# A change to a kernel

A Trainium2 kernel in Tile. Each change is traced through the code before it is run; then its result is given, and at the end why.

## The reference

~~~python
import math
import jax, jax.numpy as jnp
from jax import lax
import numpy as np
D_MODEL = 1024
BATCH = 1
SEQ = 512
DEPTH = 2
DEC_BATCH = 8
DEC_SEQ = 4
PAST_LEN = 4096
PAGE_SIZE = 128
N_RET_HEADS = 4
HD_QK = 128
HD_V = 256
D_RET_QK = N_RET_HEADS * HD_QK
D_RET_V = N_RET_HEADS * HD_V
D_CONV = 1024
CONV_W = 3
D_FF = 2816
CHUNK = 128
ROPE_BASE = 10000.0
NORM_EPS = 1e-6
N_NORMS = 6
IN_SIZES = (D_RET_QK, D_RET_QK, D_RET_V, D_RET_V, D_CONV, D_CONV, D_CONV, 2 * D_MODEL)
N_IN = sum(IN_SIZES)
kernel_name = "retention_shortconv_gated_hybrid_step"
def rmsnorm(x, g):
    xf = x.astype(jnp.float32)
    y = xf * lax.rsqrt(jnp.mean(xf * xf, axis=-1, keepdims=True) + NORM_EPS)
    return (y * g.astype(jnp.float32)).astype(x.dtype)
def head_rmsnorm(x):
    xf = x.astype(jnp.float32)
    return (xf * lax.rsqrt(jnp.mean(xf * xf, axis=-1, keepdims=True) + NORM_EPS)).astype(x.dtype)
def swiglu(x, w_up, w_down):
    gate, up = jnp.split(x @ w_up, 2, axis=-1)
    return (jax.nn.silu(gate) * up) @ w_down
def rotary(x, pos):
    d = x.shape[-1]
    half = d // 2
    inv_freq = ROPE_BASE ** (-(jnp.arange(half, dtype=jnp.float32) * 2.0 / d))
    ang = pos.astype(jnp.float32)[:, None] * inv_freq[None, :]
    cos = jnp.cos(ang)[None, :, None, :]
    sin = jnp.sin(ang)[None, :, None, :]
    xf = x.astype(jnp.float32)
    x1, x2 = xf[..., :half], xf[..., half:]
    return jnp.concatenate([x1 * cos - x2 * sin, x2 * cos + x1 * sin], axis=-1).astype(x.dtype)
def log_gammas():
    gam = 1.0 - jnp.exp(jnp.linspace(math.log(1.0 / 32), math.log(1.0 / 512), N_RET_HEADS, dtype=jnp.float32))
    return jnp.log(gam)
def retention(q, k, v, s0):
    B, T, H, _ = q.shape
    C = math.gcd(T, CHUNK)
    n = T // C
    lg = log_gammas()
    idx = jnp.arange(C, dtype=jnp.float32)
    diff = idx[:, None] - idx[None, :]
    dmat = jnp.where(diff[None] >= 0, jnp.exp(jnp.maximum(diff, 0.0)[None] * lg[:, None, None]), 0.0)
    xi = jnp.exp((idx[:, None] + 1.0) * lg[None, :])[None, :, :, None]
    zeta = jnp.exp((C - 1.0 - idx)[:, None] * lg[None, :])[None, :, :, None]
    g_chunk = jnp.exp(C * lg)[None, :, None, None]
    def to_chunks(t):
        return t.astype(jnp.float32).reshape(B, n, C, H, t.shape[-1]).transpose(1, 0, 2, 3, 4)
    def step(s, blk):
        qc, kc, vc = blk
        scores = jnp.einsum('bihd,bjhd->bhij', qc, kc) * dmat[None]
        inner = jnp.einsum('bhij,bjhe->bihe', scores, vc)
        cross = jnp.einsum('bihd,bhde->bihe', qc, s) * xi
        s_new = g_chunk * s + jnp.einsum('bjhd,bjhe->bhde', kc * zeta, vc)
        return s_new, inner + cross
    s_fin, o = lax.scan(step, s0.astype(jnp.float32), (to_chunks(q), to_chunks(k), to_chunks(v)))
    o = o.transpose(1, 0, 2, 3, 4).reshape(B, T, H, HD_V)
    return o.astype(v.dtype), s_fin.astype(s0.dtype)
def short_conv(a, buf, w):
    T = a.shape[1]
    full = jnp.concatenate([buf.astype(a.dtype), a], axis=1)
    z = sum(w[i] * full[:, i:i + T] for i in range(CONV_W))
    return z, full[:, -(CONV_W - 1):]
def mixer(u, pos, s0, buf0, w_in, conv_w, w_ret_out, w_conv_out, w_o):
    B, T, _ = u.shape
    proj = u @ w_in
    cuts = [int(c) for c in np.cumsum(IN_SIZES)[:-1]]
    q, k, v, g, bg, cg, xc, gates = jnp.split(proj, cuts, axis=-1)
    q = rotary(q.reshape(B, T, N_RET_HEADS, HD_QK), pos)
    k = rotary(k.reshape(B, T, N_RET_HEADS, HD_QK), pos) * (HD_QK ** -0.5)
    v = v.reshape(B, T, N_RET_HEADS, HD_V)
    o, s_new = retention(q, k, v, s0)
    o = head_rmsnorm(o).reshape(B, T, D_RET_V)
    o_ret = (jax.nn.silu(g) * o) @ w_ret_out
    z, buf_new = short_conv(cg * xc, buf0, conv_w)
    o_conv = (bg * z) @ w_conv_out
    gate_r, gate_c = jnp.split(jax.nn.sigmoid(gates), 2, axis=-1)
    merged = gate_r * o_ret + gate_c * o_conv
    return merged @ w_o, s_new, buf_new
def layer(x, pos, s0, buf0, norms, w_ffn1_up, w_ffn1_down, w_in, conv_w, w_ret_out, w_conv_out, w_o,
          w_ffn2_up, w_ffn2_down):
    h = x + 0.5 * rmsnorm(swiglu(rmsnorm(x, norms[0]), w_ffn1_up, w_ffn1_down), norms[1])
    m, s_new, buf_new = mixer(rmsnorm(h, norms[2]), pos, s0, buf0, w_in, conv_w, w_ret_out, w_conv_out, w_o)
    h = h + rmsnorm(m, norms[3])
    h = h + 0.5 * rmsnorm(swiglu(rmsnorm(h, norms[4]), w_ffn2_up, w_ffn2_down), norms[5])
    return h, s_new, buf_new
def setup_inputs(seed: int = 0) -> dict:
    key = jax.random.key(seed)
    ks = jax.random.split(key, 16)
    f32 = jnp.float32
    def nrm(k, shape, scale):
        return jax.random.normal(k, shape, f32) * scale
    return {
        "x_prompt": nrm(ks[0], (BATCH, SEQ, D_MODEL), 1.0),
        "x_sample": nrm(ks[1], (DEC_BATCH, DEC_SEQ, D_MODEL), 1.0),
        "state_ret": nrm(ks[2], (DEPTH, DEC_BATCH, N_RET_HEADS, HD_QK, HD_V), 1.0),
        "state_conv": nrm(ks[3], (DEPTH, DEC_BATCH, CONV_W - 1, D_CONV), 0.5),
        "norms": 1.0 + nrm(ks[4], (DEPTH, N_NORMS, D_MODEL), 0.05),
        "w_ffn1_up": nrm(ks[5], (DEPTH, D_MODEL, 2 * D_FF), D_MODEL ** -0.5),
        "w_ffn1_down": nrm(ks[6], (DEPTH, D_FF, D_MODEL), D_FF ** -0.5),
        "w_in": nrm(ks[7], (DEPTH, D_MODEL, N_IN), D_MODEL ** -0.5),
        "conv_w": nrm(ks[8], (DEPTH, CONV_W, D_CONV), CONV_W ** -0.5),
        "w_ret_out": nrm(ks[9], (DEPTH, D_RET_V, D_MODEL), D_RET_V ** -0.5),
        "w_conv_out": nrm(ks[10], (DEPTH, D_CONV, D_MODEL), D_CONV ** -0.5),
        "w_o": nrm(ks[11], (DEPTH, D_MODEL, D_MODEL), D_MODEL ** -0.5),
        "w_ffn2_up": nrm(ks[12], (DEPTH, D_MODEL, 2 * D_FF), D_MODEL ** -0.5),
        "w_ffn2_down": nrm(ks[13], (DEPTH, D_FF, D_MODEL), D_FF ** -0.5),
    }
def reference(x_prompt, x_sample, state_ret, state_conv, norms, w_ffn1_up, w_ffn1_down, w_in, conv_w,
              w_ret_out, w_conv_out, w_o, w_ffn2_up, w_ffn2_down):
    pos_p = jnp.arange(SEQ, dtype=jnp.int32)
    pos_s = PAST_LEN + jnp.arange(DEC_SEQ, dtype=jnp.int32)
    yp, ys = x_prompt, x_sample
    sp_list, bp_list, ss_list, bs_list = [], [], [], []
    for l in range(DEPTH):
        params = (norms[l], w_ffn1_up[l], w_ffn1_down[l], w_in[l], conv_w[l], w_ret_out[l], w_conv_out[l],
                  w_o[l], w_ffn2_up[l], w_ffn2_down[l])
        s0_p = jnp.zeros((BATCH, N_RET_HEADS, HD_QK, HD_V), x_prompt.dtype)
        b0_p = jnp.zeros((BATCH, CONV_W - 1, D_CONV), x_prompt.dtype)
        yp, sp, bp = layer(yp, pos_p, s0_p, b0_p, *params)
        ys, ss, bs = layer(ys, pos_s, state_ret[l], state_conv[l], *params)
        sp_list.append(sp); bp_list.append(bp); ss_list.append(ss); bs_list.append(bs)
    ret_state_prompt = jnp.stack(sp_list)
    conv_state_prompt = jnp.stack(bp_list)
    ret_state_sample = jnp.stack(ss_list)
    conv_state_sample = jnp.stack(bs_list)
    return (yp, ys, ret_state_prompt, conv_state_prompt, ret_state_sample, conv_state_sample)
_drawn_inputs = setup_inputs
def setup_inputs(seed=0):
    import zlib
    import numpy as np
    out = dict(_drawn_inputs(seed))
    spreads = {}
    factors = {}
    for name, (base, spread) in spreads.items():
        noise = np.random.default_rng([zlib.crc32(name.encode()), seed]).standard_normal(out[name].shape)
        drawn = base * np.exp(spread * noise) if base else spread * noise
        out[name] = __import__('jax').numpy.asarray(drawn.astype(out[name].dtype))
    for name, factor in factors.items():
        out[name] = (out[name] * factor).astype(out[name].dtype)
    return out
~~~

## The kernel

This version passes the check below. Parts that the changes do not touch are left out, as marked.

~~~python
import math
from contextlib import ExitStack
import numpy as np
import concourse.bass as bass
import concourse.tile as tile
from concourse import mybir
F32 = mybir.dt.float32
F32R = mybir.dt.float32r
AF = mybir.ActivationFunctionType
ALU = mybir.AluOpType
DM = 1024
SEQ = 512
# ... lines 13 to 16 left out
NT = SEQ + NS
HALF = NT // 2
# ... lines 19 to 21 left out
DV = 256
DFF = 2816
P = 128
KT = DM // P
FT = DFF // P
PARTS = [(0, 8), (8, 15), (15, 22)]
EPS = 1e-6
QK_SCALE = DQK ** -0.5
C_COS, C_SIN, C_XI, C_DM = 0, 544, 1088, 1600
C_ID, C_SEL = 2112, 2240
C_ZETA, C_ZS, C_MS, C_MB, C_NEG = 2368, 2372, 2388, 2516, 2524
C_END = 2528
I_Q, I_K, I_V, I_G, I_BG, I_CG, I_XC, I_GR, I_GC = 0, 4, 8, 16, 24, 32, 40, 48, 56
RAW_BUFS = 3
HL_BUFS = 6
LOOK = 4
U_BUFS = 47
# ... lines 39 to 49 stand in the diff
    gam = np.float32(1.0) - np.exp(lin.astype(np.float64)).astype(np.float32)
    return np.log(gam.astype(np.float64)).astype(np.float32)
def f32exp(x):
    return np.exp(x.astype(np.float32).astype(np.float64)).astype(np.float32)
def constant_table():
    c = np.zeros((P, C_END), np.float32)
    half = DQK // 2
    inv = np.power(np.float32(10000.0), -(np.arange(half, dtype=np.float32) * np.float32(2.0) / np.float32(DQK)))
    pos = np.concatenate([np.arange(SEQ), np.tile(PAST + np.arange(TS), NB)]).astype(np.float32)
    ang = (pos[:, None] * inv[None, :].astype(np.float32)).astype(np.float32).astype(np.float64)
    cos, sin = np.cos(ang).astype(np.float32).T, np.sin(ang).astype(np.float32).T
    c[:half, C_COS:C_COS + NT] = cos
    c[half:, C_COS:C_COS + NT] = cos
    c[:half, C_SIN:C_SIN + NT] = sin
    c[half:, C_SIN:C_SIN + NT] = -sin
    lg = log_gammas()
# ... lines 66 to 84 left out
class Job:
    def __init__(self, w, mv, evac, before=None, after=None):
        self.w, self.mv, self.evac, self.before, self.after = w, mv, evac, before, after
class Trunk:
    def __init__(self, ctx, tc, a):
# ... lines 90 to 93 left out
        self.wp = ctx.enter_context(tc.tile_pool(name="wts", bufs=1))
        self.pp = ctx.enter_context(tc.tile_pool(name="psum", bufs=1, space=bass.MemoryType.PSUM))
        self.uid = 0
        self.jobs = []
        self.n_loaded = self.n_prepped = 0
        self.raw, self.hl = {}, {}
# ... lines 100 to 106 left out
    def t(self, s, dt=F32):
        return self.tp.tile([P, HALF], dt, tag="t", name=self.name(s))
    def ps(self):
        return self.pp.tile([P, 512], F32, tag="mm", bufs=4, name=self.name("mm"))
    def misc(self):
        return self.pp.tile([P, 512], F32, tag="misc", bufs=4, name=self.name("misc"))
    def c(self, at, n, rows=P):
        return self.const[:rows, at:at + n]
    def hs(self, half):
        return slice(half * HALF, (half + 1) * HALF)
    def load(self, upto):
        while self.n_loaded < min(upto, len(self.jobs)):
            w = self.jobs[self.n_loaded].w
            n = w.shape[1]
            r = self.wp.tile([P, 1024], F32, tag="raw", bufs=RAW_BUFS, name=self.name("raw"))
            self.nc.sync.dma_start(out=r[:, :n], in_=w)
            self.raw[self.n_loaded] = (r, n)
            self.n_loaded += 1
    def prep_hi(self):
        i = self.n_prepped
        self.load(i + 1)
        r, n = self.raw.pop(i)
        hi = self.wp.tile([P, 1024], F32R, tag="whi", bufs=HL_BUFS, name=self.name("whi"))
        lo = self.wp.tile([P, 1024], F32R, tag="wlo", bufs=HL_BUFS, name=self.name("wlo"))
        self.nc.scalar.activation(out=hi[:, :n], in_=r[:, :n], func=AF.Copy)
        self.hl[i] = (hi, lo)
        self.n_prepped += 1
        def prep_lo(eng):
            eng.tensor_tensor(out=lo[:, :n], in0=r[:, :n], in1=hi[:, :n].bitcast(F32), op=ALU.subtract)
            self.load(i + 1 + RAW_BUFS)
        return prep_lo
    def prep(self, upto):
        while self.n_prepped < min(upto, len(self.jobs)):
            self.prep_hi()(self.nc.vector)
    def mm(self, ps, w, x, start, stop):
        self.nc.tensor.matmul(out=ps[:, :HALF], lhsT=w, rhs=x, start=start, stop=stop)
    def step(self, i, k, nk, mv, banks):
        hi, lo = self.hl[i]
        ks = slice(k * P, (k + 1) * P)
        xh, xl = mv
        for half, ps in banks:
            self.mm(ps, hi[:, ks], xh[:, self.hs(half)], k == 0, False)
            self.mm(ps, hi[:, ks], xl[:, self.hs(half)], False, False)
        for half, ps in banks:
            self.mm(ps, lo[:, ks], xh[:, self.hs(half)], False, k == nk - 1)
        self.clock += 3 * len(banks) * 0.1157
    def run(self, i):
        j = self.jobs[i]
        self.prep(i + 1 + LOOK)
        if j.before:
            j.before()
        mv = j.mv()
        banks = [(0, self.ps()), (1, self.ps())]
        for k, m in enumerate(mv):
            self.step(i, k, len(mv), m, banks)
            self.tick()
        for half, ps in banks:
            self.evac(j, half, ps)
        if j.after:
            j.after()
    def evac(self, j, half, ps):
        rest = j.evac(half, ps)
        if rest:
            rest()
    def tick(self, drain=False):
        while self.side and (drain or self.clock - self.side_at >= self.side[0][0]):
            self.side.pop(0)[1]()
    def square_sum(self, acc, half, src, f, later=None):
        nc = self.nc
        if f == 0:
            nc.scalar.activation(out=acc[:, self.hs(half)], in_=src, func=AF.Square)
# ... lines 178 to 180 left out
        a = acc[:, self.hs(half)]
        if f < KT - 1:
            nc.gpsimd.tensor_tensor(out=a, in0=a, in1=q, op=ALU.add)
            return
        def last():
            nc.vector.scalar_tensor_tensor(out=a, in0=q, scalar=EPS * DM / P, in1=a, op0=ALU.add, op1=ALU.add)
        if later is None:
            last()
        else:
            later.append(last)
    def urgent(self):
        return self.tc.high_priority(offset=URGENT)
    def rstd(self, acc, half, out, d):
        nc = self.nc
        ps = self.misc()
        nc.tensor.matmul(out=ps[:, :HALF], lhsT=self.ones, rhs=acc[:, self.hs(half)], start=True, stop=True)
        self.clock += 0.457
        y, q = self.t("y0"), self.t("yq")
        with self.urgent():
            nc.scalar.activation(out=y, in_=ps[:, :HALF], func=AF.Abs_reciprocal_sqrt, scale=1.0 / d)
            nc.scalar.activation(out=q, in_=y, func=AF.Square)
            nc.vector.scalar_tensor_tensor(out=q, in0=ps[:, :HALF], scalar=-0.5 / d, in1=q, op0=ALU.mult, op1=ALU.mult)
            nc.vector.scalar_tensor_tensor(out=out[:, self.hs(half)], in0=q, scalar=1.5, in1=y, op0=ALU.add, op1=ALU.mult)
    def split(self, hi, lo, x, sl):
        self.nc.scalar.activation(out=hi[:, sl], in_=x[:, sl], func=AF.Copy)
        self.nc.vector.tensor_tensor(out=lo[:, sl], in0=x[:, sl], in1=hi[:, sl].bitcast(F32), op=ALU.subtract)
    def gain(self, l, n, f):
        return self.par[:, (l * 6 + n) * KT + f:(l * 6 + n) * KT + f + 1]
    def ffn_jobs(self, ph):
# ... lines 210 to 212 left out
        jobs = []
        ph["y"] = {}
        for pi, (p0, p1) in enumerate(PARTS):
            hh = {}
            def pair(i, hh=hh):
                st = {}
                def mv():
                    return list(zip(ph["xh"], ph["xl"]))
                def ev_gate(half, ps):
                    g = st[half] = self.t("sg")
                    nc.vector.tensor_tensor(out=g, in0=ps[:, :HALF], in1=ph["r"][:, self.hs(half)], op=ALU.mult)
                    return lambda: nc.scalar.activation(out=g, in_=g, func=AF.Silu)
                def ev_up(half, ps):
                    if half == 0:
                        hh[i] = (self.u("hh", F32R), self.u("hl", F32R))
                    s = self.hs(half)
                    t = self.t("tu")
                    nc.vector.tensor_tensor(out=t, in0=ps[:, :HALF], in1=ph["r"][:, s], op=ALU.mult)
                    hi, lo = hh[i]
                    def rest():
                        nc.vector.tensor_tensor(out=t, in0=t, in1=st[half], op=ALU.mult)
                        nc.scalar.activation(out=hi[:, s], in_=t, func=AF.Copy)
                        nc.vector.tensor_tensor(out=lo[:, s], in0=t, in1=hi[:, s].bitcast(F32), op=ALU.subtract)
                    return rest
                return [Job(up[l, n, i], mv, ev_gate), Job(up[l, n, FT + i], mv, ev_up)]
            for i in range(p0, p1):
                jobs += pair(i)
            def dn(m, pi=pi, p0=p0, p1=p1, hh=hh):
                last = pi == len(PARTS) - 1
                def mv():
                    return [hh[i] for i in range(p0, p1)]
                def ev(half, ps):
                    s = self.hs(half)
                    if pi == 0:
                        if half == 0:
                            ph["y"][m] = self.u("y")
                        nc.scalar.activation(out=ph["y"][m][:, s], in_=ps[:, :HALF], func=AF.Copy)
                    else:
                        y = ph["y"][m][:, s]
                        nc.vector.tensor_tensor(out=y, in0=ps[:, :HALF], in1=y, op=ALU.add)
                        if last:
                            self.y_stats(ph, m, half)
                return Job(down[l, n, m, :, p0 * P:p1 * P], mv, ev)
            jobs += [dn(m) for m in range(KT)]
        return jobs
    def y_stats(self, ph, m, half):
        if m == 0 and half == 0:
            ph["yacc"] = self.u("yacc")
        later = ph.setdefault("last", []) if half else None
        self.square_sum(ph["yacc"], half, ph["y"][m][:, self.hs(half)], m, later)
    def mix_jobs(self, ph):
# ... lines 264 to 266 left out
        jobs = []
# ... lines 268 to 270 left out
        def mv():
            return list(zip(ph["xh"], ph["xl"]))
        def rot(half, ps, dst, s):
# ... lines 274 to 277 left out
            nc.vector.scalar_tensor_tensor(out=d, in0=ps[:, :HALF], scalar=s, in1=cr[:, sl], op0=ALU.mult, op1=ALU.mult)
            for o, i in ((slice(64, 128), slice(0, 64)), (slice(0, 64), slice(64, 128))):
                nc.vector.scalar_tensor_tensor(out=t[o, :], in0=ps[i, :HALF], scalar=s, in1=sr[i, sl],
                                               op0=ALU.mult, op1=ALU.mult)
            nc.vector.tensor_tensor(out=d, in0=d, in1=t, op=ALU.add)
        def head(h):
# ... lines 284 to 292 left out
            def ev_v(e):
                def ev(half, ps):
                    if half == 0:
                        st["v"][e] = self.u("v")
                    s = self.hs(half)
                    nc.vector.tensor_tensor(out=st["v"][e][:, s], in0=ps[:, :HALF], in1=ph["r"][:, s], op=ALU.mult)
                return ev
            def ev_g(e):
                def ev(half, ps):
                    if half == 0:
                        st["sg"][e] = self.u("sg")
                    s = self.hs(half)
                    g = st["sg"][e][:, s]
                    nc.vector.tensor_tensor(out=g, in0=ps[:, :HALF], in1=ph["r"][:, s], op=ALU.mult)
                    nc.scalar.activation(out=g, in_=g, func=AF.Silu)
                return ev
# ... lines 309 to 311 left out
            return [Job(w[l, I_Q + h], mv, ev_q), Job(w[l, I_K + h], mv, ev_k),
                    Job(w[l, I_V + 2 * h], mv, ev_v(0)), Job(w[l, I_V + 2 * h + 1], mv, ev_v(1)),
                    Job(w[l, I_G + 2 * h], mv, ev_g(0)), Job(w[l, I_G + 2 * h + 1], mv, ev_g(1), after=go)]
        def conv(f):
            st = {}
            def ev_cg(half, ps):
                t = st[half] = self.t("cg")
                nc.vector.tensor_tensor(out=t, in0=ps[:, :HALF], in1=ph["r2"][:, self.hs(half)], op=ALU.mult)
            def ev_xc(half, ps):
                if half == 0:
                    A = st["A"] = self.u("A")
                    S = st["S"] = self.tp.tile([P, NB, 6], F32, tag="as", bufs=2, name=self.name("as"))
                    nc.gpsimd.memset(A[:, 0:2], 0.0)
                    nc.gpsimd.tensor_copy(S[:, :, 0:2], ph["sc"][:, f])
                A, S = st["A"], st["S"]
                t = st[half]
                n = HALF if half == 0 else SEQ - HALF
                nc.vector.tensor_tensor(out=A[:, 2 + half * HALF:2 + half * HALF + n], in0=ps[:, :n], in1=t[:, :n],
                                        op=ALU.mult)
                if half == 1:
                    nc.vector.tensor_tensor(out=S[:, :, 2:6], in0=ps[:, n:HALF].rearrange("p (b j) -> p b j", j=TS),
                                            in1=t[:, n:HALF].rearrange("p (b j) -> p b j", j=TS), op=ALU.mult)
                    z = st["z"] = self.u("z")
                    zs = z[:, SEQ:NT].rearrange("p (b j) -> p b j", j=TS)
                    cw = [self.cw[:, (l * 3 + i) * KT + f:(l * 3 + i) * KT + f + 1] for i in range(3)]
                    nc.scalar.activation(out=z[:, :SEQ], in_=A[:, 0:SEQ], func=AF.Copy, scale=cw[0])
                    nc.scalar.activation(out=zs, in_=S[:, :, 0:4], func=AF.Copy, scale=cw[0])
                    for i in (1, 2):
                        nc.vector.scalar_tensor_tensor(out=z[:, :SEQ], in0=A[:, i:i + SEQ], scalar=cw[i],
# ... lines 341 to 343 left out
                    nc.gpsimd.tensor_copy(ph["cs"][:, f, 0:2], A[:, SEQ:SEQ + 2])
                    nc.gpsimd.tensor_copy(ph["cs"][:, f, 2:18].rearrange("p (b j) -> p b j", j=2), S[:, :, 4:6])
            def ev_bg(half, ps):
                s = self.hs(half)
                t = self.t("bg")
                nc.vector.tensor_tensor(out=t, in0=ps[:, :HALF], in1=ph["r"][:, s], op=ALU.mult)
# ... lines 350 to 354 left out
            return [Job(w[l, I_CG + f], mv, ev_cg), Job(w[l, I_XC + f], mv, ev_xc), Job(w[l, I_BG + f], mv, ev_bg)]
        def split_bz(f):
            bzhl[f] = (self.u("bh", F32R), self.u("bl", F32R))
            self.split(*bzhl[f], bz.pop(f), slice(0, NT))
        def split_ret(f):
            rhl[f] = (self.u("rh", F32R), self.u("rl", F32R))
            self.split(*rhl[f], ret.pop(f), slice(0, NT))
        def out_pair(m, wi, wo, hl, last):
            st = {}
            def ev_gate(half, ps):
# ... lines 365 to 368 left out
                nc.vector.tensor_tensor(out=g, in0=ps[:, :HALF], in1=ph["r"][:, s], op=ALU.mult)
                nc.scalar.activation(out=g, in_=g, func=AF.Sigmoid)
            def ev_out(half, ps):
                s = self.hs(half)
                g = st["g"][:, s]
                nc.vector.tensor_tensor(out=g, in0=ps[:, :HALF], in1=g, op=ALU.mult)
                if not last:
                    rm[m] = st["g"]
                    return
                if half == 0 and (m < 3 or m == KT - 1):
# ... lines 379 to 384 left out
            return [Job(w[l, wi + m], mv, ev_gate), Job(wo[l, m], lambda: [hl[f] for f in range(KT)], ev_out)]
# ... lines 386 to 388 left out
        def ready_ret():
            self.tick(drain=True)
            for f in range(KT):
# ... lines 392 to 395 left out
        def ready_merged():
            for m in range(3, KT - 1):
                mhl[m] = (self.u("mh", F32R), self.u("ml", F32R))
                self.split(*mhl[m], rm.pop(m), slice(0, NT))
        def wo(m):
            def ev(half, ps):
                if half == 0:
                    ph["y"][m] = self.u("y")
                nc.scalar.activation(out=ph["y"][m][:, self.hs(half)], in_=ps[:, :HALF], func=AF.Copy)
                self.y_stats(ph, m, half)
            return Job(a["w_o"][l, m], lambda: [mhl[f] for f in range(KT)], ev)
        def out_states():
            nc.gpsimd.dma_start(out=a["conv_out"][l], in_=ph["cs"])
        for h in range(NH):
            jobs += head(h)
        first = len(jobs)
        for f in range(3):
            jobs += conv(f)
        jobs[first].before = square_r
        first = len(jobs)
        for m in range(KT):
            jobs += out_pair(m, I_GR, a["w_ret_out"], rhl, False)
        jobs[first].before = ready_ret
        first = len(jobs)
        for f in range(3, KT):
            jobs += conv(f)
        jobs[first].before = ready_conv
        jobs[-1].after = out_states
        for m in range(KT):
            jobs += out_pair(m, I_GC, a["w_conv_out"], bzhl, True)
        jobs[-1].before = ready_merged
        jobs += [wo(m) for m in range(KT)]
        return jobs
    def mix_start(self, ph):
        nc, l = self.nc, ph["l"]
        ph["cosr"], ph["sinr"] = self.u("cosr"), self.u("sinr")
        ph["sc"] = self.tp.tile([P, KT, NB, 2], F32, tag="sc", bufs=1, name=self.name("sc"))
        ph["cs"] = self.tp.tile([P, KT, 18], F32, tag="cs", bufs=1, name=self.name("cs"))
        nc.gpsimd.dma_start(out=ph["sc"], in_=self.a["state_conv"][l])
    def mix_tables(self, ph, half):
        nc, s = self.nc, self.hs(half)
        r = ph["r"][:, s]
        nc.vector.tensor_tensor(out=ph["cosr"][:, s], in0=r, in1=self.c(C_COS, NT)[:, s], op=ALU.mult)
        nc.vector.tensor_tensor(out=ph["sinr"][:, s], in0=r, in1=self.c(C_SIN, NT)[:, s], op=ALU.mult)
    def retention(self, ph, st):
# ... lines 441 to 446 left out
        S = slice(SEQ, NT)
# ... lines 448 to 450 left out
        def every_b(at):
            return self.c(at, TS).unsqueeze(1).to_broadcast([P, NB, TS])
# ... lines 453 to 458 left out
        nc.vector.tensor_tensor(out=k4[:, :, 1], in0=kb, in1=k4[:, :, 0].bitcast(F32), op=ALU.subtract)
        for e in range(2):
# ... lines 461 to 463 left out
            nc.vector.tensor_tensor(out=v4[:, 1], in0=vb, in1=v4[:, 0].bitcast(F32), op=ALU.subtract)
# ... lines 465 to 470 left out
        nc.vector.tensor_tensor(out=qm[:, :, NS:NS + TS], in0=bj(qx), in1=qm[:, :, 0:TS].bitcast(F32), op=ALU.subtract)
# ... lines 472 to 474 left out
        def split_state(g):
            hi, lo = d["hl", g] = self.u("s0h", F32R, [P, 2, DV]), self.u("s0l", F32R, [P, 2, DV])
            nc.scalar.activation(out=hi, in_=d["s0", g], func=AF.Copy)
            nc.vector.tensor_tensor(out=lo, in0=d["s0", g], in1=hi.bitcast(F32), op=ALU.subtract)
        load_state(0)
        load_state(1)
        def s_transposes():
            ps = self.misc()
# ... lines 483 to 487 left out
            nc.scalar.activation(out=d["v4"][:, 0:DV], in_=ps[:, P:3 * P], func=AF.Copy)
            nc.scalar.activation(out=d["kps"][:, 0:P], in_=ps[:, 0:P], func=AF.Copy)
# ... lines 490 to 494 left out
        def s_scores():
            ps = self.misc()
# ... lines 497 to 506 left out
        def s_group(g):
            px, py = self.misc(), self.misc()
            hi, lo = d.pop(("hl", g))
            n = 0
            for b in range(2):
                lhsT = self.qm[:, (2 * g + b) * P:(2 * g + b + 1) * P]
                for x in (hi, lo):
# ... lines 514 to 522 left out
            if g == 0:
                nc.scalar.activation(out=oc, in_=px[:64, :DV], func=AF.Copy)
            else:
                nc.vector.tensor_tensor(out=oc, in0=px[:64, :DV], in1=oc, op=ALU.add)
            s0 = d.pop(("s0", g))
# ... lines 528 to 536 left out
        def p_tk():
            ps = self.misc()
# ... lines 539 to 542 left out
            nc.scalar.activation(out=d["kn"][:, :SEQ], in_=ps, func=AF.Copy, scale=self.c(C_ZETA + h, 1))
        def p_tv(i):
            ps = self.misc()
            for c in range(2):
                for e in range(2):
                    at = (2 * i + c) * P
                    nc.tensor.transpose(ps[:, (2 * c + e) * P:(2 * c + e + 1) * P], v[e][:, at:at + P], ident)
            self.clock += 0.44
            d["vn", i] = self.u("vn")
            nc.scalar.activation(out=d["vn", i][:, :SEQ], in_=ps, func=AF.Copy)
        def p_scores():
            ps = self.misc()
            for c in range(4):
                cs = slice(c * P, (c + 1) * P)
# ... lines 557 to 566 left out
        def vn(c, e0, e1):
            at = (c % 2) * DV
            return d["vn", c // 2][:, at + e0:at + e1]
        def state(c):
            return d["S", (c - 1) // 2][:, ((c - 1) % 2) * DV:((c - 1) % 2 + 1) * DV]
        def p_states(i):
            ps = self.misc()
# ... lines 574 to 587 left out
        def p_out(e):
            ps = self.misc()
            for c in range(4):
                cs = slice(c * P, (c + 1) * P)
# ... lines 592 to 598 left out
            nc.scalar.activation(out=d["o", e][:, :SEQ], in_=ps, func=AF.Copy)
        def s_out():
            ps = self.misc()
# ... lines 602 to 605 left out
            d["acc"] = self.u("hacc")
            q1 = self.u("hsq")
            for e in range(2):
                nc.scalar.activation(out=d["o", e][:, S], in_=ps[:, e * P:e * P + NS], func=AF.Copy)
            nc.scalar.activation(out=d["acc"], in_=d["o", 0], func=AF.Square)
            nc.scalar.activation(out=q1, in_=d["o", 1], func=AF.Square)
            nc.vector.scalar_tensor_tensor(out=d["acc"], in0=q1, scalar=EPS * DV / P, in1=d["acc"],
                                           op0=ALU.add, op1=ALU.add)
            for e in range(2):
                nc.gpsimd.tensor_tensor(out=sg[e], in0=d["o", e], in1=sg[e], op=ALU.mult)
        def h_norm():
            rh = self.u("rh")
            for half in range(2):
                self.rstd(d["acc"], half, rh, DV)
            for e in range(2):
                nc.vector.tensor_tensor(out=sg[e], in0=sg[e], in1=rh, op=ALU.mult)
                ph["ret"][2 * h + e] = sg[e]
            d.clear()
        self.side_at = self.clock
        self.side += [(1.5, s_transposes), (3.0, p_tk), (4.5, s_scores), (6.0, lambda: p_tv(0)), (7.5, lambda: s_group(0)),
# ... lines 626 to 639 stand in the diff
    def pre_tiles(self, nxt):
        nxt["acc"], nxt["r"] = self.u("acc"), self.u("r")
        nxt["xh"] = [self.u("xh", F32R) for _ in range(KT)]
        nxt["xl"] = [self.u("xl", F32R) for _ in range(KT)]
    def pre_hi(self, nxt, f, half):
        s = self.hs(half)
        self.nc.scalar.activation(out=nxt["xh"][f][:, s], in_=self.x[:, f, s], func=AF.Copy,
                                  scale=self.gain(nxt["l"], nxt["pre"], f))
    def pre_lo(self, nxt, f, half):
        s = self.hs(half)
        self.nc.vector.scalar_tensor_tensor(
            out=nxt["xl"][f][:, s], in0=self.x[:, f, s], scalar=self.gain(nxt["l"], nxt["pre"], f),
            in1=nxt["xh"][f][:, s].bitcast(F32), op0=ALU.mult, op1=ALU.subtract)
    def pre_sum(self, nxt, f, half):
        self.square_sum(nxt["acc"], half, self.x[:, f, self.hs(half)], f)
    def chain(self, ev, at, ph, nxt, half):
        nc, s = self.nc, self.hs(half)
        ts = {}
        def scale(f):
            t = ts[f] = self.t("yg")
            nc.vector.scalar_tensor_tensor(out=t, in0=ph["y"][f][:, s], scalar=self.gpost(ph, f), in1=ph["ry"][:, s],
                                           op0=ALU.mult, op1=ALU.mult)
        def add(f):
            x = self.x[:, f, s]
            nc.vector.tensor_tensor(out=x, in0=x, in1=ts.pop(f), op=ALU.add)
            if nxt is None:
                nc.sync.dma_start(out=self.a["y"][f, :, s], in_=x)
        for f in range(KT):
            t = at + STEP * f
            ev(t, lambda f=f: scale(f))
            ev(t + STEP + 0.4, lambda f=f: add(f))
# ... lines 671 to 677 stand in the diff
        def step(k):
# ... lines 679 to 685 stand in the diff
            ev(at + n * d, lambda n=n: part(n))
        return banks
    def boundary(self, ph, nxt, i):
        nc, script = self.nc, []
        def ev(t, fn):
# ... lines 691 to 720 stand in the diff
            self.head_rest(nxt, i + TAIL)
    def play(self, script):
        E = mybir.EngineType
        with self.tc.manual_schedule(engines={E.DVE, E.Activation, E.Pool}):
            for _, _, fn in sorted(script, key=lambda e: e[:2]):
                fn()
    def later_prep(self, ev, hi, lo, eng):
        d = []
        ev(hi, lambda: d.append(self.prep_hi()))
        ev(lo, lambda: d[0](eng))
    def head_script(self, ev, nxt, i0):
        nc = self.nc
# ... lines 733 to 763 stand in the diff
        hl = self.hl
        for n in range(3):
            hl[n] = (self.wp.tile([P, 1024], F32R, tag="whi", bufs=HL_BUFS, name=self.name("whi")),
# ... lines 767 to 801 stand in the diff
        nc.sync.dma_start(out=self.cw, in_=a["conv_w"])
        for l in range(DEPTH):
            for n, s in ((0, 0.5), (1, 1.0), (2, 0.5)):
                src = self.par[:, (l * 6 + 2 * n + 1) * KT:(l * 6 + 2 * n + 2) * KT]
                nc.vector.tensor_scalar(out=self.gp[:, (l * 3 + n) * KT:(l * 3 + n + 1) * KT], in0=src, scalar1=s,
                                        scalar2=None, op0=ALU.mult)
    def trunk(self):
        nc, a = self.nc, self.a
        lg = log_gammas()
        self.g_chunk = f32exp(np.float32(P) * lg)
        self.g_sample = f32exp(np.float32(TS) * lg)
        self.const = self.cp.tile([P, C_END], F32, tag="ct", name="ct")
        self.par = self.cp.tile([P, DEPTH * 6 * KT], F32, tag="par", name="par")
        self.cw = self.cp.tile([P, DEPTH * 3 * KT], F32, tag="cw", name="cw")
        self.gp = self.cp.tile([P, DEPTH * 3 * KT], F32, tag="gp", name="gp")
        self.qm = self.cp.tile([P, NB * (P + TS)], F32R, tag="qm", name="qm")
        self.l1 = self.cp.tile([P, P], F32R, tag="l1", name="l1")
        self.x = self.cp.tile([P, KT, NT], F32, tag="x", name="x")
# ... lines 820 to 824 left out
        for l in range(DEPTH):
            phases += [dict(kind="ffn", l=l, n=0, pre=0), dict(kind="mix", l=l, pre=2), dict(kind="ffn", l=l, n=1, pre=4)]
        for ph in phases:
            starts.append(len(self.jobs))
            self.jobs += self.mix_jobs(ph) if ph["kind"] == "mix" else self.ffn_jobs(ph)
        starts.append(len(self.jobs))
        self.begin(phases[0])
        for n, ph in enumerate(phases):
            i1 = starts[n + 1]
            for i in range(starts[n] + HEAD, i1 - TAIL):
                self.run(i)
            self.boundary(ph, phases[n + 1] if n + 1 < len(phases) else None, i1 - TAIL)
# ... lines 837 to 846 left out
def kernel(**inputs):
# ... lines 848 to 850 left out
    x = np.concatenate([i["x_prompt"].reshape(SEQ, DM), i["x_sample"].reshape(NS, DM)], 0)
    arrays = {
        "x": np.ascontiguousarray(x.T).reshape(KT, P, NT),
        "state_ret": np.ascontiguousarray(i["state_ret"]),
        "state_conv": np.ascontiguousarray(
            i["state_conv"].reshape(DEPTH, NB, 2, KT, P).transpose(0, 4, 3, 1, 2)),
        "norms": np.ascontiguousarray(i["norms"].reshape(DEPTH * 6 * KT, P).T),
        "conv_w": np.ascontiguousarray(i["conv_w"].reshape(DEPTH * 3 * KT, P).T),
# ... lines 859 to 866 left out
    outs = {
        "y": (KT, P, NT),
        "ret_p": (DEPTH, NH, DQK, DV),
        "ret_s": (DEPTH, NB, NH, DQK, DV),
        "conv_out": (DEPTH, P, KT, 18),
    }
    nc = bacc.Bacc("TRN2", target_bir_lowering=False, num_devices=1)
    dram = {n: nc.dram_tensor("in_" + n, v.shape, F32, kind="ExternalInput").ap() for n, v in arrays.items()}
    for n, s in outs.items():
        dram[n] = nc.dram_tensor("out_" + n, s, F32, kind="ExternalOutput").ap()
# ... lines 877 to 879 left out
    y = np.ascontiguousarray(got["y"].reshape(DM, NT).T)
    cs = got["conv_out"].transpose(0, 3, 2, 1).reshape(DEPTH, 18, DM)
    return (
        y[:SEQ].reshape(1, SEQ, DM),
        y[SEQ:].reshape(NB, TS, DM),
        got["ret_p"].reshape(DEPTH, 1, NH, DQK, DV),
        np.ascontiguousarray(cs[:, :2]).reshape(DEPTH, 1, 2, DM),
        got["ret_s"],
        np.ascontiguousarray(cs[:, 2:]).reshape(DEPTH, NB, 2, DM),
    )
~~~

## The check

Each version is built for the chip and then run in the instruction-level simulator with its race detector on. The run must end, and the outputs must be finite and agree with the reference within bounds. A version can fail by a data race, a semaphore race, a deadlock, NaN or inf, wrong values, a read of memory that it has not written, or a refusal by the build. The simulator fills memory that was never written with NaN and refuses most reads of bytes that still belong to an earlier tile. Tile gives a tile its slot at its first write; tiles of one tag take their slots in the order in which the code first writes them, while other ready work may be reordered; a deadlock over slots is found when the kernel is built. The race detector takes semaphore waits and drains, with what follows from them, as order. Queue order serves between TensorE's matmuls and transposes, except in the row-tile case below; on another engine it does not order a compute instruction's write after an earlier compute instruction's read, whatever the distance. It also counts as data races, when nothing orders them, two engines on one PSUM bank and 32-partition quadrant, reads included; two matmuls from different row tiles of one tiling mode into one bank and quadrant; and two Pool instructions in which different Q7 cores both read or both write the same 16 partitions, the cores being counted from each operand's start partition. A wait on an engine's compute instruction covers its earlier compute instructions. Most reads of SBUF or PSUM bytes last written under another tensor's name are refused, padding included.

## Change 1, to the kernel above

~~~diff
--- before.py
+++ after.py
@@ -39,11 +39,14 @@
 T_BUFS = 12
 TAIL = 5
 HEAD = 5
+RSTD_AT = 5
 MM = 0.1157
 STEP = 1.2
-CHAIN_A = 3.8
-ONES_B = 1.7
+CHAIN_A = 3.2
+LAST_B = 1.2
+ONES_B = 3.3
 CHAIN_B = 3.9
+SUM_LAG = 3.0
 URGENT = 300
 def log_gammas():
     lin = np.linspace(math.log(1.0 / 32), math.log(1.0 / 512), NH, dtype=np.float32)
@@ -626,14 +629,10 @@
                       (9.0, lambda: p_tv(1)), (11.5, lambda: s_group(1)), (13.0, p_scores), (15.5, lambda: s_group(2)),
                       (17.0, lambda: p_states(0)), (19.5, lambda: s_group(3)), (21.0, lambda: p_states(1)),
                       (24.0, lambda: p_out(0)), (26.5, lambda: p_out(1)), (29.0, s_out), (34.0, h_norm)]
-    def run_part(self, i, half, mid=None, at=0, ps=None):
+    def run_part(self, i, half, ps, k0=0, k1=KT):
         mv = self.jobs[i].mv()
-        ps = self.ps() if ps is None else ps
-        for k, m in enumerate(mv):
-            self.step(i, k, len(mv), m, [(half, ps)])
-            if mid and k == at:
-                mid()
-        return ps
+        for k in range(k0, min(k1, len(mv))):
+            self.step(i, k, len(mv), mv[k], [(half, ps)])
     def gpost(self, ph, f):
         at = (ph["l"] * 3 + ph["pre"] // 2) * KT + f
         return self.gp[:, at:at + 1]
@@ -671,7 +670,7 @@
             if nxt is not None:
                 ev(t + STEP + 0.8, lambda f=f: self.pre_hi(nxt, f, half))
                 ev(t + 2 * STEP + 0.8, lambda f=f: self.pre_lo(nxt, f, half))
-                ev(t + STEP + 1.2, lambda f=f: self.pre_sum(nxt, f, half))
+                ev(t + STEP + (1.2 if half else SUM_LAG), lambda f=f: self.pre_sum(nxt, f, half))
     def head_part(self, ev, at, nxt, i0, half):
         banks = [self.ps() for _ in range(3)]
         d = KT * 3 * MM
@@ -679,7 +678,8 @@
             for n in range(3):
                 self.step(i0 + n, k, KT, (nxt["xh"][k], nxt["xl"][k]), [(half, banks[n])])
         def part(n):
-            banks.append(self.run_part(i0 + n, half, ps=self.misc() if n == 4 else None))
+            banks.append(self.misc() if n == 4 else self.ps())
+            self.run_part(i0 + n, half, banks[n])
         for k in range(KT):
             ev(at + k * d / KT * 3, lambda k=k: step(k))
         for n in range(3, HEAD):
@@ -691,30 +691,34 @@
             script.append((t, len(script), fn))
         mvs = [self.jobs[i + n].mv() for n in range(TAIL)]
         d = len(mvs[0]) * 3 * MM
+        tb = -d * TAIL
         banks = {}
         self.prep(i + HL_BUFS)
         self.tc.keep_in_program_order(nc.scalar.preload_act_table(AF.Abs_reciprocal_sqrt))
         ph["ry"] = self.u("ry")
         def part(n, half):
-            banks[n, half] = self.run_part(i + n, half)
+            banks[n, half] = self.ps()
+            self.run_part(i + n, half, banks[n, half], 0, RSTD_AT if (n, half) == (0, 1) else KT)
+        def between():
+            self.rstd(ph["yacc"], 0, ph["ry"], DM)
+            self.run_part(i, 1, banks[0, 1], RSTD_AT)
         for half in range(2):
             at = -d * TAIL * (2 - half)
             for n in range(TAIL):
                 ev(at + d * n, lambda n=n, half=half: part(n, half))
                 ev(at + d * (n + 1) + 0.1, lambda n=n, half=half: self.evac(self.jobs[i + n], half, banks[n, half]))
-        tb = -d * TAIL
-        ev(tb + 0.5, lambda: self.rstd(ph["yacc"], 0, ph["ry"], DM))
+        ev(tb + RSTD_AT * 3 * MM, between)
         if nxt is not None:
             self.pre_tiles(nxt)
         self.chain(ev, tb + CHAIN_A, ph, nxt, 0)
-        ev(1.0, lambda: ph["last"].pop()())
+        ev(LAST_B, lambda: ph["last"].pop()())
         ev(ONES_B, lambda: self.rstd(ph["yacc"], 1, ph["ry"], DM))
         self.chain(ev, CHAIN_B, ph, nxt, 1)
         if nxt is not None:
+            V, G = nc.vector, nc.gpsimd
             self.head_script(ev, nxt, i + TAIL)
-            for n, (hi, lo, eng) in enumerate(((tb + d + 0.9, tb + d + 1.9, nc.gpsimd),
-                                               (tb + 2 * d + 0.9, tb + 2 * d + 1.9, nc.gpsimd),
-                                               (tb + 3 * d + 2, 3.0, nc.vector), (tb + 4 * d + 2, 7.0, nc.vector))):
+            for hi, lo, eng in ((tb + d + 0.9, tb + d + 1.9, G), (tb + 2 * d + 0.9, tb + 2 * d + 1.9, G),
+                                (tb + 3 * d + 2, 3.0, V), (tb + 4 * d + 2, 7.0, V), (6.0, 7.0, G), (20.0, 21.0, G)):
                 self.later_prep(ev, hi, lo, eng)
         self.play(script)
         if nxt is not None:
@@ -733,31 +737,38 @@
         d = KT * 3 * MM
         if nxt["kind"] == "mix":
             self.mix_start(nxt)
-        nxt["b0"] = self.head_part(ev, 0.0, nxt, i0, 0)
-        nxt["out"] = []
-        def copy(n):
-            t = self.t("out")
-            nc.scalar.activation(out=t, in_=nxt["b0"][n][:, :HALF], func=AF.Copy)
-            nxt["out"].append(t)
-        for n in range(3):
-            ev(3 * d + 0.1 + 0.3 * n, lambda n=n: copy(n))
+        banks, out = [], [{}, {}]
+        banks.append(self.head_part(ev, 0.0, nxt, i0, 0))
+        def copy(n, half):
+            t = out[half][n] = self.t("out")
+            nc.scalar.activation(out=t, in_=banks[half][n][:, :HALF], func=AF.Copy)
+        todo = []
+        def rest(half):
+            first = (3, 4) if nxt["kind"] == "mix" else ()
+            for n in (*first, *(n for n in range(HEAD) if n not in first)):
+                if n == 0 and first:
+                    self.mix_tables(nxt, half)
+                todo.append(self.jobs[i0 + n].evac(half, out[half].get(n, banks[half][n])))
+            if half == 1:
+                for fn in todo:
+                    if fn:
+                        fn()
         ev(3 * d + 0.5, lambda: self.rstd(nxt["acc"], 0, nxt["r"], DM))
-        nxt["b1"] = self.head_part(ev, HEAD * d, nxt, i0, 1)
-        ev(HEAD * d + 3 * d + 0.5, lambda: self.rstd(nxt["acc"], 1, nxt["r"], DM))
-        def first_half():
-            if nxt["kind"] == "mix":
-                self.mix_tables(nxt, 0)
-            for n in range(HEAD):
-                self.evac(self.jobs[i0 + n], 0, nxt["out"][n] if n < 3 else nxt["b0"][n])
-        ev(HEAD * d + 2.5, first_half)
+        banks.append(self.head_part(ev, HEAD * d, nxt, i0, 1))
+        ev((HEAD + 3) * d + 0.5, lambda: self.rstd(nxt["acc"], 1, nxt["r"], DM))
+        for half in range(2):
+            for n in range(3):
+                ev((HEAD * half + 3) * d + 0.1 + 0.3 * n, lambda n=n, half=half: copy(n, half))
+        ev(HEAD * d + 2.5, lambda: rest(0))
+        nxt["rest"] = lambda: rest(1)
     def head_rest(self, nxt, i0):
-        self.prep(i0 + HEAD + 2)
-        if nxt["kind"] == "mix":
-            self.mix_tables(nxt, 1)
-        for n in range(HEAD):
-            self.evac(self.jobs[i0 + n], 1, nxt["b1"][n])
+        nxt["rest"]()
     def begin(self, ph):
         nc, a = self.nc, self.a
+        script = []
+        def ev(t, fn):
+            script.append((t, len(script), fn))
+        nc.scalar.preload_act_table(AF.Abs_reciprocal_sqrt)
         nc.sync.dma_start(out=self.par, in_=a["norms"])
         xin = a["x"].rearrange("f p t -> p f t")
         raw = [self.wp.tile([P, 1024], F32, tag="raw", bufs=RAW_BUFS, name=self.name("raw")) for _ in range(3)]
@@ -767,35 +778,56 @@
                      self.wp.tile([P, 1024], F32R, tag="wlo", bufs=HL_BUFS, name=self.name("wlo")))
         self.pre_tiles(ph)
         A, B = self.hs(0), self.hs(1)
-        for g in range(2):
-            fs, ks = slice(4 * g, 4 * g + 4), slice(512 * g, 512 * g + 512)
-            nc.sync.dma_start(out=self.x[:, fs, A], in_=xin[:, fs, A])
-            for n in range(3):
-                nc.sync.dma_start(out=raw[n][:, ks], in_=self.jobs[n].w[:, ks])
-        for g in range(2):
-            fs = slice(4 * g, 4 * g + 4)
-            nc.sync.dma_start(out=self.x[:, fs, B], in_=xin[:, fs, B])
+        def load_x(f0, f1, s):
+            nc.sync.dma_start(out=self.x[:, f0:f1, s], in_=xin[:, f0:f1, s])
+        def load_w(n, g):
+            nc.sync.dma_start(out=raw[n][:, 512 * g:512 * g + 512], in_=self.jobs[n].w[:, 512 * g:512 * g + 512])
+        load_x(0, 2, A)
+        for n in range(3):
+            load_w(n, 0)
+        load_x(2, 4, A)
+        load_x(4, 8, A)
+        for n in range(3):
+            load_w(n, 1)
+        load_x(0, 4, B)
         self.n_loaded = self.n_prepped = 3
-        for g in range(2):
+        def w_hi(n, g):
             ks = slice(512 * g, 512 * g + 512)
+            nc.scalar.activation(out=hl[n][0][:, ks], in_=raw[n][:, ks], func=AF.Copy)
+        def w_lo(n, g):
+            ks = slice(512 * g, 512 * g + 512)
+            nc.vector.tensor_tensor(out=hl[n][1][:, ks], in0=raw[n][:, ks], in1=hl[n][0][:, ks].bitcast(F32),
+                                    op=ALU.subtract)
+        def x(f, half):
+            self.pre_hi(ph, f, half)
+            self.pre_lo(ph, f, half)
+        def w(n, g):
+            w_hi(n, g)
+            w_lo(n, g)
+        t = -9.0
+        for fn in (lambda: x(0, 0), lambda: w(0, 0), lambda: w(1, 0), lambda: w(2, 0), lambda: x(1, 0), lambda: x(2, 0),
+                   lambda: x(3, 0), lambda: x(4, 0), lambda: w(0, 1), lambda: w(1, 1), lambda: w(2, 1),
+                   lambda: x(5, 0), lambda: x(6, 0), lambda: x(7, 0)):
+            ev(t, fn)
+            t += 0.1
+        def more():
+            self.load(5)
+            load_x(4, 8, B)
+            self.load(6)
             for n in range(4):
-                self.pre_hi(ph, 4 * g + n, 0)
-                self.pre_lo(ph, 4 * g + n, 0)
-                if n < 3:
-                    hi, lo = hl[n]
-                    nc.scalar.activation(out=hi[:, ks], in_=raw[n][:, ks], func=AF.Copy)
-                    nc.vector.tensor_tensor(out=lo[:, ks], in0=raw[n][:, ks], in1=hi[:, ks].bitcast(F32), op=ALU.subtract)
-        self.load(6)
-        for f in range(KT):
-            self.pre_sum(ph, f, 0)
-        for f in range(KT):
-            self.pre_hi(ph, f, 1)
-            self.pre_lo(ph, f, 1)
-        self.prep(5)
-        for f in range(KT):
-            self.pre_sum(ph, f, 1)
-        script = []
-        self.head_script(lambda t, fn: script.append((t, len(script), fn)), ph, 0)
+                x(n, 1)
+            for f in range(KT):
+                self.pre_sum(ph, f, 0)
+            self.prep(5)
+            for n in range(4, 8):
+                x(n, 1)
+            for f in range(KT):
+                self.pre_sum(ph, f, 1)
+        ev(-1.0, more)
+        self.head_script(ev, ph, 0)
+        V, G = nc.vector, nc.gpsimd
+        for hi, lo, eng in ((18.0, 19.0, V), (20.0, 21.0, G)):
+            self.later_prep(ev, hi, lo, eng)
         self.play(script)
         self.head_rest(ph, 0)
         nc.sync.dma_start(out=self.const, in_=a["consts"])
~~~

### Trace

1. Hunks, in order.
- Constants: `RSTD_AT = 5`, `CHAIN_A` 3.2, `LAST_B` 1.2, `ONES_B` 3.3, `SUM_LAG` 3.0. They are script times only, except `RSTD_AT`, which is also a k index.
- `run_part` takes a bank and a k range.
- `chain`: `pre_sum` of half 0 moves later.
- `head_part`: banks are appended, then `run_part` is called.
- `boundary`: the first tail job's half 1 is cut at k=5 with `rstd` between; two more `later_prep` (tags raw, whi, wlo).
- `head_script`: both halves of jobs 0 to 2 are copied to tag "t"; evacuations go through `rest`, with their second parts held in `todo`.
- `begin`: loads are regrouped, the splits enter the script, and two `later_prep` replace the prep in `head_rest`.

2. Does the cut accumulation cover every k? `part(0, 1)` runs k 0 to 4 and `between` runs `range(5, min(8, len(mv)))`. A `w_o` tail has 8 steps (5, 6, 7); the last ffn part has 7 (5, 6). Start is at `k == 0` and stop at `k == nk - 1`, with nk the full length. `between` sits at tb+1.74, and `part(1, 1)` at tb+d is 2.43 or 2.78 later than tb. Evacuation at tb+d+0.1 follows both. The ones matmul inside uses a "misc" tile, another bank, so its start flag clears no bits of the open group. Complete.

3. Is `yacc` half 0 finished at `between`? Its last addition comes in the evacuation of tail n=4, half 0, at tb+0.1, and `later` is None for half 0. Yes. For half 1, evacuation n=4 at 0.1 appends to `ph["last"]`, the pop is at 1.2, and `rstd` at 3.3. Producers precede readers in the script.

4. Chain and head reads, d=2.43 in the tail. Chain A: `scale(0)` at tb+3.2, after ry. `pre_lo(f)` is at tb+6.4+1.2f: f=0 at -5.75, f=3 at -2.15, f=7 at 2.65; head step k is at 1.04k: 0, 3.1, 7.3. Half 1: `pre_lo` at 7.1+1.2f, f=7 at 15.5, against steps from 13.9 to 21.2. `pre_sum` of half 0, f=7, at tb+15.8=3.65, and `rstd` at 8.83. Every read has its writer earlier.

5. PSUM. At 0.0 the head writes three "mm" tiles while tail bank (4,1) is live: four of four. Part 3 at 8.33 takes that bank, evacuated at 0.1. Copies at 8.43, 8.73 and 9.03 free three banks before half 1's steps at 13.9. Half 1's part 3 at 22.2 needs a slot: half 0's part 3 is read by `rest(0)` at 16.4. Part 4 takes "misc". `banks[half][n]` is evaluated eagerly, yet part 4 is appended at 11.1, before 16.4. For half 1 the call is after `play`, so all five entries exist. Closed for banks.

6. whi slots, six per tag. `prep(i + HL_BUFS)` reaches job i+5. The old four later preps are i+6 to i+9. The new one at 6.0 is i+10, taking the slot of tail job i+4, whose last matmul is near 0. The one at 20.0 is i+11: jobs i+5 to i+10 are all live, and job i+5 (head 0) is still read by `step(7)` of half 1 at 21.2. Is this a cycle? ACT is held in program order, so it stops at this write until the PE has read the slot. The remaining steps need xh and xl (latest 15.5) and banks freed by copies at 9.03. Nothing issued on ACT after 20.0 feeds them. The PE therefore proceeds, the slot is released and ACT resumes; Pool's lo at 21.0 waits likewise. It costs a stall, without a cycle, and the release is a tracked dependence.

7. Raw slots, three. Lo of i+8 at 3.0 loads up to i+11, so the hi of i+10 at 6.0 has its data. At 7.0 the lo of i+9 (pushed earlier, DVE) loads i+12; then the lo of i+10 loads i+13. At 20.0 raw i+11 is present. Each load's slot is freed by a lo already emitted. Lo of i+9 at 7.0 also precedes its use in part 4 at 11.1. The total reaches i+12 exclusive, the same as the removed `prep(i0 + HEAD + 2)`.

8. Tag "t", 12 slots. In ffn, `rest(0)` leaves sg, tu, sg, tu, sg alive until `todo` runs: 5. Next, copies 0 and 1, y0, yq and copy 2 make at most 10. In `rest(1)` the first sg makes 11; y0 and yq end with `rstd`, and each out tile ends after its one read. So live tiles after the five evacuations are 10 plus transients. Could the fifteen first writes wrap onto a held tile? Slots come from a free pool, so a held one is passed over. Before 16.4, chain tiles (latest add 13.9) and squares are already done. It fits, with little to spare.

9. Does deferral lose a value? `rest` of `ev_up` closes over its own t, `st[half]`, hi, lo and s. `todo` keeps the order Silu, up, Silu, up, Silu for half 0, then half 1, so `st[half]` is activated before the product. The list is created per `head_script`, and runs only when half is 1. Job 5 (up of pair 2) follows `head_rest`, after its gate's Silu.

10. Mix order: jobs 3 and 4 (V, G) first, then `mix_tables` before job 0. cosr and sinr are written ahead of `rot`. r of half 0 is from 8.83 and half 1 from 22.7. The rotary reads now take in0 from SBUF copies in half 1 too: `ps[i, :HALF]` and `sr[i, sl]` start at the same partition, 0 or 64, so the two SBUF inputs share a quadrant. The Trainium skill names two inputs in different quadrants as the hang; here there are none.

11. `begin`. x A arrives in (0,2), (2,4), (4,8), weights in two halves, and x B (0,4); the (4,8) B load is in `more`, before `x(4..7, 1)`. Script order: x(0,0), w(0..2,0), x(1..4,0), w(0..2,1), x(5..7,0): all eight xh/xl and both halves of hl 0 to 2 are written by -7.7, before step 0 at 0.0. `self.load(5)` takes raws 0 and 1 after all their reads were emitted, and `load(6)` takes raw 2. `prep(5)` makes jobs 3 and 4; 18.0 makes job 5 in the sixth slot; 20.0 makes job 6 in job 0's slot, the case of step 6. acc gets its sums in `more`, before `rstd`. par is loaded first. Where `ones` is set is left out, but `rstd` ran in this place before as well, with the same operand.

12. New operands: Pool's lo subtracts SBUF from SBUF, never PSUM; ACT copies PSUM to fp32 SBUF. Both are legal. Table switches between Silu and the reciprocal root have loads put in by the back end, as the ScalarE page says; the preload in `begin` changes only timing.

13. Weighing: no read lacks its writer, and no slot wait closes on itself. The riskiest access is the whi write at 20.0 into a slot still being read, closed by the 15.5 and 9.03 producers. Second is tag "t" with its deferred tiles. If either failed it would be a deadlock at build; a pass is expected.

Verdict before the run: it passes the check (chance of passing: 76 in 100).

### Result

The version passed the check.

## Why change 1 passed

A near version gave wrong values:

~~~text
output 0 (1, 512, 1024): relative error 6.810e-02 (under 2e-2 is asked for); farthest at (0, 75, 84): -6.327826976776123 for -5.489048004150391
output 1 (8, 4, 1024): relative error 1.927e-05 (under 2e-2 is asked for); farthest at (1, 0, 734): 0.5474569201469421 for 0.547660231590271
output 2 (2, 1, 4, 128, 256): relative error 2.560e-02 (under 2e-2 is asked for); farthest at (1, 0, 3, 116, 38): -3.277283191680908 for -3.0467159748077393
output 3 (2, 1, 2, 1024): relative error 2.954e-03 (under 2e-2 is asked for); farthest at (1, 0, 1, 403): 2.4769744873046875 for 2.498115062713623
[cut]
~~~

From that version to this one (the hunks that bear on the fault; 3 others are left out):

~~~diff
--- before.py
+++ after.py
@@ -40,9 +40,10 @@
 TAIL = 5
 HEAD = 5
+RSTD_AT = 5
 MM = 0.1157
 STEP = 1.2
 CHAIN_A = 3.2
 LAST_B = 1.2
-ONES_B = 2.2
+ONES_B = 3.3
 CHAIN_B = 3.9
 SUM_LAG = 3.0
@@ -629,12 +630,8 @@
                       (17.0, lambda: p_states(0)), (19.5, lambda: s_group(3)), (21.0, lambda: p_states(1)),
                       (24.0, lambda: p_out(0)), (26.5, lambda: p_out(1)), (29.0, s_out), (34.0, h_norm)]
-    def run_part(self, i, half, mid=None, at=0, ps=None):
+    def run_part(self, i, half, ps, k0=0, k1=KT):
         mv = self.jobs[i].mv()
-        ps = self.ps() if ps is None else ps
-        for k, m in enumerate(mv):
-            self.step(i, k, len(mv), m, [(half, ps)])
-            if mid and k == at:
-                mid()
-        return ps
+        for k in range(k0, min(k1, len(mv))):
+            self.step(i, k, len(mv), mv[k], [(half, ps)])
     def gpost(self, ph, f):
         at = (ph["l"] * 3 + ph["pre"] // 2) * KT + f
@@ -700,6 +698,9 @@
         ph["ry"] = self.u("ry")
         def part(n, half):
-            mid = (lambda: self.rstd(ph["yacc"], 0, ph["ry"], DM)) if half == 1 and n == 0 else None
-            banks[n, half] = self.run_part(i + n, half, mid, 4)
+            banks[n, half] = self.ps()
+            self.run_part(i + n, half, banks[n, half], 0, RSTD_AT if (n, half) == (0, 1) else KT)
+        def between():
+            self.rstd(ph["yacc"], 0, ph["ry"], DM)
+            self.run_part(i, 1, banks[0, 1], RSTD_AT)
         for half in range(2):
             at = -d * TAIL * (2 - half)
@@ -707,4 +708,5 @@
                 ev(at + d * n, lambda n=n, half=half: part(n, half))
                 ev(at + d * (n + 1) + 0.1, lambda n=n, half=half: self.evac(self.jobs[i + n], half, banks[n, half]))
+        ev(tb + RSTD_AT * 3 * MM, between)
         if nxt is not None:
             self.pre_tiles(nxt)
~~~

The easiest place to break is the `rstd` of `yacc` half 0, now placed inside the half-1 part of the first tail job. The last addition to that half (m = 7) is emitted by the evacuation of tail job 4 at `at + d * (n + 1) + 0.1`, which is tb+0.1. `between` stands at `tb + RSTD_AT * 3 * MM`, about tb+1.74. `play` sorts by these times and Tile takes its dependences from program order, so the ones matmul reads all eight squares.

The near version called `rstd` as `mid`, inside `part(0, 1)`, whose event is at tb itself. All its instructions were emitted before the tb+0.1 event, even those after k = 4. The matmul read a legally written but partial sum, without m = 7 and its EPS term.

Seven of eight squares make `ry` too large by about sqrt(8/7) = 1.069. That likely explains the 6.810e-02 on output 0, farthest at token 75, in half 0. The sample tokens lie in half 1 and stay at 1.927e-05. The prompt states inherit smaller errors. No race is reported, since the order is definite but wrong. The rule comes from the code's script times and from Tile's dependence tracking. In the kernel before the change, `tb + 0.5` gave the same protection. A chip run is not run; the emitted order would be the same there.

The trace in hindsight. Step 3 decided it: the last half-0 addition at tb+0.1 against `between` at tb+1.74, which is exactly the order the near version broke. Step 13 nevertheless ranked the whi write at 20.0 as riskiest and did not name this one. Recounts agree: d is 2.43 for seven steps and 2.78 for eight; step 6 has jobs i+5 to i+10 in six slots; step 8 has 5+3+2 = 10, then 11 of 12 tiles. Step 11 rested partly on the left-out setting of `ones`. The pass settles, for the build and the simulator, the slot waits of step 6, the deferred "t" tiles of step 8 and the early writes in `begin`.

To carry over. When a reader of an accumulator moves into a callback of a time-sorted script, compare the event time at which its code is emitted with that of the last addition: everything inside one event is emitted at that event's place, so a late k index does not move it past a later event.
